# A change to a kernel

A Trainium2 kernel in raw Bass. Each change is traced through the code before it is run; then its result is given, and at the end why.

## The inputs

From the reference program:

~~~python
D_MODEL = 1024
BATCH = 1
SEQ = 512
DEPTH = 2
A_HEADS = 4
A_HEAD_DIM = 64
A_WIDTH = A_HEADS * 2 * A_HEAD_DIM
Q_BLOCK = 128
B_WIDTH = 512
B_GROUPS = 4
B_GROUP_DIM = B_WIDTH // B_GROUPS
B_CHUNK = 128
C_HEADS = 8
C_HEAD_DIM = 64
C_WIDTH = C_HEADS * C_HEAD_DIM
C_PATTERNS = ((128, 1), (512, 4), (2048, 16))
C_BLOCK = 128
N_BRANCH = 3
BRANCH_WIDTH = 512
IN_COLS = 4 * A_WIDTH + 3 * B_WIDTH + 4 * C_WIDTH + N_BRANCH * D_MODEL
ROPE_THETA = 500000.0
ROPE_FRAC = 4
EPS = 1e-6
HEAD_DIM = 64
GROUP_HEADS = 4
GROUP_WIDTH = GROUP_HEADS * HEAD_DIM
N_GROUPS = 4
MIX_WIDTH = N_GROUPS * GROUP_WIDTH
BLOCK = 128
NEG_INF = -1e30
FOX_H = GROUP_HEADS
FOX_BIAS_INIT = 3.0
MLA_H = GROUP_HEADS
MLA_Q_RANK = D_MODEL // 4
MLA_KV_RANK = D_MODEL // 8
MLA_NOPE = HEAD_DIM
MLA_ROPE = HEAD_DIM // 2
MLA_V = HEAD_DIM
ROPE_THETA_2 = 10000.0
SB_H = GROUP_HEADS
SWA_H = GROUP_HEADS
SWA_KV_H = 2
WINDOW = 128
D_FF = ((8 * D_MODEL + 767) // 768) * 256
ALPHA = (2.0 * DEPTH) ** 0.25
def setup_inputs(seed=0):
    out = dict(first_inputs(seed))
    for name, value in second_inputs(seed + 1).items():
        if name != "x":
            out[name + "_2"] = value
    return out
def setup_inputs(seed=0):
    import zlib
    import numpy as np
    out = dict(_drawn_inputs(seed))
    spreads = {}
    factors = {'lam_k1': 2.705,
     'lam_q2': 2.928,
     'subln_g': 3.949,
     'sgu_ln_g': 7.19,
     'sgu_ln_b': 8.0,
     'fox_b_f_2': 64.0,
     'mla_g_q_2': 8.0,
     'mla_g_kv_2': 7.242,
     'swa_sinks_2': 7.216,
     'mix_g_2': 5.257}
    for name, (base, spread) in spreads.items():
        noise = np.random.default_rng([zlib.crc32(name.encode()), seed]).standard_normal(out[name].shape)
        drawn = base * np.exp(spread * noise) if base else spread * noise
        out[name] = __import__('jax').numpy.asarray(drawn.astype(out[name].dtype))
    for name, factor in factors.items():
        out[name] = (out[name] * factor).astype(out[name].dtype)
    return out
~~~

## The kernel

This version passes the check below. Parts that the changes do not touch are left out, as marked.

~~~python
import math
from contextlib import ExitStack
import concourse.bass as bass
from concourse import mybir
F32 = mybir.dt.float32
F32R = mybir.dt.float32r
I32 = mybir.dt.int32
ALU = mybir.AluOpType
ACT = mybir.ActivationFunctionType
AX = mybir.AxisListType
DEPTH = 2
SEQ = 512
D = 1024
P = 128
NB = SEQ // P
KD = D // P
UNIT = 1024
RAW = 4
AHEAD = 2
EPS = 1e-6
LN_EPS = 1e-5
ALPHA = (2.0 * DEPTH) ** 0.25
NEG = -(2.0 ** 100)
HD = 64
B1_V = 0
B1_UZ = 4
B1_HEADS = 12
B1_GATE = 44
GATE_TURN = 4
B1_OUT = 80
B1_UNITS = 88
N_ATT = 8
N_A = 4
B2_PACKED = (("wq0",), ("wk",), ("wv",), ("cq0",), ("cq1",), ("wq1",), ("ckv",), ("kr",), ("uq0", "uqr", "uk0", "uv0"), ("sq0",),
             ("uq1", "uk1", "uv1"), ("gates",), ("sk0",), ("sv0",), ("sq1",), ("sk1",), ("sv1",),
             ("fq0",), ("fk0",), ("fv0",), ("fq1",), ("fk1",), ("fv1",))
GATES_AT = B2_PACKED.index(("gates",))
B2_RING = B2_PACKED[:GATES_AT] + B2_PACKED[GATES_AT + 1:]
B2_TILES = tuple(name for unit in B2_RING for name in unit)
B2_KT = {"uq0": 2, "uq1": 2, "uqr": 2, "uk0": 1, "uk1": 1, "uv0": 1, "uv1": 1}
B2_WO = len(B2_RING)
MIX_TILES = ((len(B2_TILES) + 1) // 2, len(B2_TILES) // 2)
FF_PARTS = (12, 10)
FF_FIRST = (0, FF_PARTS[0])
B2_FFN = B2_WO + 8
B2_PART = (B2_FFN, B2_FFN + 3 * FF_PARTS[0])
B2_UNITS = B2_FFN + 3 * sum(FF_PARTS)
C_IDENT, C_ONES, C_NTRI, C_NONES, C_ROPE1, C_ROPE2, C_UPPER = (P * i for i in range(7))
C_SEL = 7 * P
C_INV = C_SEL + 4 * P
C_KEEP = C_INV + 8
M_CAUSAL, M_STRICT = 0, P
M_MULT = 2 * P
M_WIDTH = M_MULT + SEQ
P1_NORM, P1_SUBLN, P1_LAM, P1_INIT, P1_KEEP = 0, 8, 9, 9 + 4 * HD, 10 + 4 * HD
P1_COLS = 11 + 4 * HD
P2_GQ, P2_GKV, P2_MIX, P2_BF, P2_SINK = 0, 2, 3, 11, 12
P2_GIN, P2_BIN, P2_G1, P2_B1 = 16, 24, 32, 40
P2_COLS = 48
COLS = max(P1_COLS, P2_COLS)
ROWP = 2048
class Steps:
    def __init__(self, eng, sem):
        self.eng, self.sem, self.n = eng, sem, 0
    def __call__(self, ins):
        ins.then_inc(self.sem, 1)
        self.n += 1
        return self.n
    def wait(self, value=None):
        self.eng.wait_ge(self.sem, self.n if value is None else value)
TOTAL1 = {"unit_done": B1_UNITS, "tile_out0": 20 + 3 * KD, "tile_out1": 20 + 3 * KD, "tok_ready": 3 * (NB - 1), "tok_out": 2 * NB,
          "r_ready": 16, "r_out": 16, "rot_loaded0": 64 * N_ATT, "rot_loaded1": 64 * N_ATT, "qk_ready": 2 * N_ATT, "qk_placed": 96 * N_ATT,
          "scores_ready": 64, "max_ready": 64, "probs_ready": 64, "probs_normed": 32, "t_ready": 48, "t_out": 48,
          "pv_done": 32, "o_out": N_ATT, "sq_ready": N_A, "rs_ready": N_A, "z_ready": 4 + N_ATT, "v_ready": NB,
# ... lines 75 to 81 stand in the diff
          "latent_ready": 3, "gu_ready": 22}
class Counts:
    def __init__(self, names, stage):
        self.names, self.ones, self.twos = names, min(stage, DEPTH), max(stage - DEPTH, 0)
    def __call__(self, sem, value):
        name = self.names.get(sem.num, "")
        return self.ones * TOTAL1.get(name, 0) + self.twos * TOTAL2.get(name, 0) + value
def program(nc, x_in, pos_in, const_in, mask_in, swa_in, rope2_in, col_in, w_in, row1_in,
            row2_in, out):
    ctx = ExitStack()
    with ctx:
        base = nc.sbuf_base
        top = [(base + 31) // 32 * 32]
        addr = {}
        def sb(name, shape, dt=F32, at=None):
            size = 4
            for s in shape[1:]:
                size *= s
            offset = top[0] if at is None else at
            addr[name] = offset
            if at is None:
                top[0] += (size + 31) // 32 * 32
            return nc.alloc_sbuf_tensor_at(name, shape, dt, offset=offset)
        names = {}
        def sem(name):
            made = ctx.enter_context(nc.semaphore(name))
            names[made.num] = name
            return made
        x = sb("x", [P, NB, D])
        h_hi = sb("h_hi", [P, KD, SEQ], F32R)
        h_lo = sb("h_lo", [P, KD, SEQ], F32R)
        raw_w = [sb(f"raw_w{s}", [P, UNIT]) for s in range(RAW)]
        w_lo = [sb(f"w_lo{s}", [P, UNIT], F32R, at=addr[f"raw_w{s}"]) for s in range(RAW)]
        w_hi = [sb(f"w_hi{s}", [P, UNIT], F32R) for s in range(RAW)]
        act_hi = sb("act_hi", [P, 12, SEQ], F32R)
        act_lo = sb("act_lo", [P, 12, SEQ], F32R)
        const = sb("const", [P, C_KEEP])
        ident_r = sb("ident_r", [P, P], F32R)
        sbmask = sb("sbmask", [P, P])
        sbmask_r = sb("sbmask_r", [P, P], F32R, at=addr["sbmask"])
        causal = sb("causal", [P, SEQ])
        mult = sb("mult", [P, SEQ])
        swa = sb("swa", [P, 4, 2 * P])
        cos = sb("cos", [P, SEQ])
        sin = sb("sin", [P, SEQ])
        rowp = sb("rowp", [P, ROWP])
        colp = sb("colp", [P, COLS])
        small = sb("small", [P, 64])
        ext = [sb(f"ext{i}", [P, SEQ]) for i in range(4)]
        junk = sb("junk", [P, D], at=addr["ext0"])
        shared = top[0]
        qs = [sb(f"qs{i}", [P, SEQ]) for i in range(2)]
        ks = [sb(f"ks{i}", [P, SEQ]) for i in range(2)]
        vs = [sb(f"vs{i}", [P, NB, P]) for i in range(2)]
        raw_t = [sb(f"raw_t{i}", [P, SEQ]) for i in range(2)]
        prob = [sb(f"prob{i}", [P, SEQ]) for i in range(2)]
        pn = [sb(f"pn{i}", [P, SEQ]) for i in range(2)]
        pT = [sb(f"pT{i}", [P, SEQ]) for i in range(2)]
        sz = [sb(f"sz{i}", [P, SEQ]) for i in range(2)]
        z_t = sb("z_t", [P, SEQ])
        nrm = sb("nrm", [P, SEQ])
        rope_a = sb("rope_a", [P, SEQ])
        rope_b = sb("rope_b", [P, SEQ])
        ytmp = sb("ytmp", [P, SEQ])
        rot_t = [sb(f"rot_t{i}", [P, SEQ], at=addr["swa"] + 4 * SEQ * i) for i in range(2)]
        hn = [sb(f"hn{tb}", [P, D], at=shared + 4 * D * (tb % 2) + 16 * D * (tb // 2)) for tb in range(NB)]
# ... lines 148 to 173 left out
        k_lo = [[sb(f"k_lo{2 * i + m}", [P, SEQ], F32R, at=at) for m, at in enumerate(pair)]
                for i, pair in enumerate(((addr["ks0"], addr["ks1"]), (addr["rope_b"], addr["const"] + 4 * C_SEL)))]
        q_lo = sb("q_lo", [P, SEQ], F32R, at=addr["qs0"])
        sq_tmp = rope_b
        sq_hi = sb("sq_hi", [P, SEQ], F32R, at=addr["rope_b"])
# ... lines 179 to 205 left out
        small_done = sem("small_done")
        unit_done = sem("unit_done")
        tile_out = [sem(f"tile_out{b}") for b in range(2)]
        tok_ready = sem("tok_ready")
        tok_out = sem("tok_out")
# ... lines 211 to 223 left out
        r_ready = sem("r_ready")
        r_out = sem("r_out")
        rot_loaded = [sem(f"rot_loaded{i}") for i in range(2)]
        rot_cleared = sem("rot_cleared")
        qk_ready = sem("qk_ready")
# ... lines 229 to 256 left out
        gate_in = sem("gate_in")
        key_placed = sem("key_placed")
# ... lines 259 to 301 left out
        def block_of(h, half, tb):
            return h[:, 4 * half:4 * half + 4, tb * P:(tb + 1) * P]
        def by_k(bank):
            return bank[:, :].rearrange("p (k t) -> p k t", t=P)
        def normed(e, tb, half):
            return (NB + 1) * e + tb + 1 + (half if tb == NB - 1 else 0) - 1 if e else tb + 1
        def place(e, tb, half):
            return 2 * NB * e + (2 * tb + half if e else NB * half + tb) + 1
        def entry_transpose(pe, e, tb, src, halves=(0, 1)):
# ... lines 311 to 316 left out
            for half in halves:
                if half and e and tb == NB - 1:
                    pe.wait_ge(norm_in, normed(e, tb, 1))
                for k in range(4):
                    last = nc.tensor.transpose(entry_banks(e, tb)[half][:, k * P:(k + 1) * P],
                                               src[:, (4 * half + k) * P:(4 * half + k + 1) * P], ident)
                last.then_inc(xt_ready, 1)
        def entry_hi(act, e, tb, halves=(0, 1)):
            for half in halves:
                act.wait_ge(xt_ready, place(e, tb, half))
                nc.scalar.activation(block_of(h_hi, half, tb), by_k(entry_banks(e, tb)[half]), ACT.Copy).then_inc(xt_hi, 1)
        def entry_lo(dve, e, tb, halves=(0, 1)):
            for half in halves:
                dve.wait_ge(xt_hi, place(e, tb, half))
                nc.vector.tensor_tensor(block_of(h_lo, half, tb), by_k(entry_banks(e, tb)[half]),
                                        block_of(h_hi, half, tb).bitcast(F32), ALU.subtract).then_inc(xt_lo, 1)
# ... lines 333 to 363 left out
        def tile_part(pe, n, b, before, ks, kt=KD, mov=None, at=0, done=unit_done):
# ... lines 365 to 404 left out
        def tok_unit(pe, n0, j, units, kts, st_hi, st_lo, before, banks=TOK):
            split_wait(pe, n0 + j)
            for tb in range(NB):
                if j == 0 and before:
                    pe.wait_ge(tok_out, before - NB + tb + 1)
                last = tok_block(n0 + j, j, tb, kts, st_hi, st_lo, banks)
                if j == units - 1 and tb < NB - 1:
                    last.then_inc(tok_ready, 1)
# ... lines 413 to 417 left out
        def tok_group_by_block(pe, n0, units, kts, st_hi, st_lo, before, operand, after, banks=TOK):
# ... lines 419 to 423 left out
        def tok_rest_by_block(pe, n0, units, kts, st_hi, st_lo, after, banks=TOK):
            for tb in range(NB):
# ... lines 426 to 431 left out
                if tb < NB - 1:
                    last.then_inc(tok_ready, 1)
                after(tb)
        def tok_wait(dve, before, tb, n_end):
            if tb < NB - 1:
                dve.wait_ge(tok_ready, before + tb + 1)
# ... lines 438 to 483 left out
        def masked_max(bank, mask, to, low):
            return nc.vector.tensor_tensor_reduce(out=to, in0=bank, in1=mask, scale=-1.0, scalar=3.0e38,
# ... lines 486 to 501 left out
        for step in range(STEPS):
            for half in range(2):
                PARTS[step, half], queue = queue[:QUOTA[step][half]], queue[QUOTA[step][half]:]
                ENDS[step, half] = [name for name, k in PARTS[step, half] if k == B2_KT.get(name, KD) - 1]
# ... lines 506 to 509 left out
        for n, unit in enumerate(B2_RING):
            at = 0
            for name in unit:
                WHERE[name] = (n, at)
                at += B2_KT.get(name, KD)
                before = sum(signal is small_done for signal, _ in DONE.values())
                DONE[name] = (unit_done, n + 1) if name == unit[-1] else (small_done, before + 1)
# ... lines 517 to 520 left out
        ROTATE2 = {5: "kr", 6: "qr"}
        GATE_STEP = 13
        rot2 = {"kr": rope_b, "qr": nrm}
# ... lines 524 to 526 left out
        assert len(R1) == TOTAL1["r_out"] and len(R2) == TOTAL2["r_out"]
        assert sum(signal is small_done for signal, _ in DONE.values()) == TOTAL2["small_done"]
# ... lines 529 to 539 left out
        def v_name(a):
            return "wv" if KIND[a] == SWA else f"{PREFIX[KIND[a]]}v{a % 2}"
        def v_of(a):
            return vw_t if KIND[a] == SWA else vs[a % 2]
        def head_of(a, m):
            i = a % 2
            return i + 2 * m if KIND[a] == SWA else 2 * i + m
        def first_key(a, qb):
            return max(0, qb - 1) * P if KIND[a] == SWA else 0
        def u_of(a, qb, m):
            return 8 * SOFTMAX[a] + 2 * qb + m
        def w_of(a, j):
            return 8 * (a - SB0) + 2 * j
        def banks(a, qb):
            if KIND[a] == SB:
                return (S, T)[qb % 2]
            return PT if a == N_ATT - 1 and qb % 2 == 0 else S
        def probs_at(a, qb):
            return sz if KIND[a] == FOX and qb % 2 else prob
        def sb_weights_at(j):
            return pT if j % 2 else (z_t, qr_t)
        def softplus_at(j):
            return pn if j % 2 else (rope_a, ext[3])
        def sums_of(a, j):
            return 6 * (a - SB0) + 2 * j
        WO_BANKS = ((*PT, S[0], R), (*T, O, S[1]))
        TAIL = STEPS - NB - 1
        assert not any(PARTS[step, half] for step in range(TAIL, STEPS) for half in range(2))
        OUT_FILL = {TAIL + 2: 0, TAIL + 3: 1}
        OUT_AT = (ext[0], ext[1], ext[0], ext[1], ext[0], ext[1], ext[3], rope_a)
        def step_before(a, qb, steps=1):
            return divmod(NB * a + qb - steps, NB) if NB * a + qb >= steps else None
        def is_sb(step):
            return step >= 0 and KIND[step // NB] == SB
        mla_scale = (HD + HD // 2) ** -0.5
        def sync_program(sp):
            def load(n):
                r = TURN[n]
                if r >= RAW:
                    sp.wait_ge(unit_done, RING[r - RAW] + 1)
                if n in KR_UNITS:
                    raw = raw_w[r % RAW][:, :].rearrange("p (k c) -> p k c", c=P)
                    gates = stored_at(n) - KR_AT + GATES_AT
                    for unit, cols in ((stored_at(n), slice(32, P)), (gates, slice(0, 32))):
                        sp.dma_start(raw[:, :, cols], w_in[unit, :, :].rearrange("p (k c) -> p k c", c=P)[:, :, cols]) \
                          .then_inc(raw_loaded[r % RAW], 16)
                    return
                sp.dma_start(raw_w[r % RAW][:, :], w_in[stored_at(n), :, :]).then_inc(raw_loaded[r % RAW], 16)
            def load_extra(e, freed):
                sp.wait_ge(unit_done, freed)
                for i in range(2):
                    n = FIRST_OF[e] + i
                    sp.dma_start(raw_of(n), w_in[stored_at(n), :, :]).then_inc(extra_loaded[i], 16)
            sp.dma_start(const[:, 0:2 * P], const_in[:, 0:2 * P]).then_inc(ident_loaded, 16)
            sp.dma_start(colp[:, :], col_in[0, :, :]).then_inc(cols_loaded, 16)
            for tb in range(NB):
                sp.dma_start(x[:, tb, :], x_in[tb * P:(tb + 1) * P, :]).then_inc(x_loaded[tb], 16)
                if tb < 2:
                    load(tb)
            load(2)
            load(3)
            sp.dma_start(cos[:, :].bitcast(I32), pos_in.partition_broadcast(P)).then_inc(pos_loaded, 16)
            sp.dma_start(const[:, C_INV:C_KEEP], const_in[:, C_INV:C_KEEP]).then_inc(inv_loaded, 16)
            sp.dma_start(const[:, 2 * P:C_SEL], const_in[:, 2 * P:C_SEL]).then_inc(params_loaded, 16)
            sp.dma_start(rowp[:, :], row1_in[0, :, :]).then_inc(rows_loaded, 16)
            sp.dma_start(causal[:, SEQ - P:SEQ], mask_in[:, M_CAUSAL:M_CAUSAL + P]).then_inc(masks_loaded, 16)
# ... lines 606 to 614 stand in the diff
                    for which, tile in enumerate("qk"):
                        if head_unit(tile, f) == n:
                            sp.wait_ge(tile_out[n % 2], at(tile_out[n % 2], before1(n) + 1))
                            exchange(rot_t[which], raw_t[which], which, HD, 8)
            def place1(at, n):
                for f in range(N_ATT):
                    for which, tile in enumerate("qk"):
                        if head_unit(tile, f) == n:
                            sp.wait_ge(qk_ready, at(qk_ready, 2 * f + which + 1))
                            for m in range(2):
                                own, other = slice(HD * m, HD * m + HD), slice(HD * (1 - m), HD * (2 - m))
                                dst = (k_two if which else q_two)[f % 2][m]
                                src = dst if which else q_lo
                                sp.dma_start(dst[other, :].bitcast(F32), src[own, :].bitcast(F32)).then_inc(qk_placed, 16)
                                if which:
                                    lo = k_lo[f % 2][m]
                                    sp.dma_start(lo[other, :].bitcast(F32), lo[own, :].bitcast(F32)).then_inc(qk_placed, 16)
            def exchange2(at, n):
                for which, (name, tile) in enumerate((("kr", "kr"), ("qr", "uqr"))):
                    if WHERE[tile][0] == n:
                        t = TILE[tile]
                        sp.wait_ge(tile_out[t % 2], at(tile_out[t % 2], t // 2 + 1))
                        exchange(rot2[name], raw_t[which], which, 32, 16, 0 if which else 32)
                        if which:
                            sp.wait_ge(qk_ready, at(qk_ready, 1))
                            sp.dma_start(z_t[0:32, :], z_t[32:64, :]).then_inc(key_placed, 16)
            for stage in range(2 * DEPTH):
                layer, n0 = stage % DEPTH, first_unit(stage)
                at = Counts(names, stage)
                for n in range(n0 if stage else RAW, first_unit(stage + 1)):
                    if n not in EXTRA:
                        load(n)
                    if stage < DEPTH:
                        if n == n0 + B1_OUT + 3:
                            load_extra(ENTRY1[1] if stage == 0 else ENTRY2[0], n0 + B1_OUT)
                        if n == n0 + B1_HEADS + RAW:
                            sp.wait_ge(rot_cleared, stage + 1)
                        exchange1(at, n - RAW - n0)
                        place1(at, n - RAW - 1 - n0)
                        if n == n0 + PARAMS1:
                            sp.dma_start(colp[:, :], col_in[stage + 1, :, :]).then_inc(cols_loaded, 16)
                            if stage + 1 < DEPTH:
                                sp.dma_start(rowp[:, :], row1_in[stage + 1, :, :]).then_inc(rows_loaded, 16)
                            else:
                                sp.dma_start(const[:, C_SEL:C_INV], const_in[:, C_SEL:C_INV]).then_inc(sel_loaded, 16)
                                sp.dma_start(swa[:, :, :], swa_in.rearrange("p (h c) -> p h c", h=4)).then_inc(swa_loaded, 16)
                                sp.dma_start(gain_row[:, :], row2_in[0, 0, :, 0:D]).then_inc(final_loaded, 16)
                                sp.dma_start(cos[:, :], rope2_in[0, :, :]).then_inc(rope2_loaded, 16)
                                sp.dma_start(sin[:, :], rope2_in[1, :, :]).then_inc(rope2_loaded, 16)
                        continue
                    exchange2(at, n - RAW - n0)
                    if n == n0 + B2_FFN:
                        sp.dma_start(ln_row[:, :], row2_in[layer, 1, :, :]).then_inc(ln_rows_loaded, 16)
                    elif n == n0 + B2_FFN + 2 and stage + 1 < 2 * DEPTH:
                        sp.dma_start(colp[:, :], col_in[stage + 1, :, :]).then_inc(cols_loaded, 16)
                    elif n == n0 + B2_WO + 4:
                        load_extra(ENTRY_FF[layer], n0 + B2_WO + 2)
                    elif n == first_unit(stage + 1) - 4 and stage + 1 < 2 * DEPTH:
                        load_extra(ENTRY2[layer + 1], n0 + B2_PART[1])
                    elif n == n0 + B2_FFN + 6:
                        sp.dma_start(ln_row[:, :], row2_in[layer, 2, :, :]).then_inc(ln_rows_loaded, 16)
            for tb in range(NB - 1):
                sp.wait_ge(final_ready, tb + 1)
                sp.dma_start(out[tb * P:(tb + 1) * P, :], x[:, tb, :]).then_inc(stored, 16)
            sp.wait_ge(final_ready, NB)
            sp.dma_start(out[(NB - 1) * P:NB * P, 0:SEQ], x[:, NB - 1, 0:SEQ]).then_inc(stored, 16)
# ... lines 681 to 711 left out
        def tensor_block1(pe, layer):
            at, n0, e = Counts(names, layer), layer * B1_UNITS, ENTRY1[layer]
            def v_block(j, tb):
# ... lines 715 to 720 left out
                elif j == NB - 1:
                    last.then_inc(tok_ready, 1)
# ... lines 723 to 763 left out
            def mix(g):
                pe.wait_ge(vb_ready, at(vb_ready, 2 * NB))
                if g:
                    pe.wait_ge(r_out, at(r_out, g))
# ... lines 768 to 770 left out
                last.then_inc(r_ready, 1)
            def tile1(n, half):
                tile_part(pe, n0 + n, n % 2, at(tile_out[n % 2], before1(n)), range(4 * half, 4 * half + 4))
            for g in range(4):
                for j in range(2):
                    for half in range(2):
                        tile1(B1_UZ + 2 * g + j, half)
                if g:
                    mix(g - 1)
            def v_transpose(f):
                n = head_unit("v", f)
                pe.wait_ge(tile_out[n % 2], at(tile_out[n % 2], before1(n) + 1))
                pe.wait_ge(r_out, at(r_out, R1["v", f]))
                for b in range(NB):
                    last = nc.tensor.transpose(R[:, b * P:(b + 1) * P], raw_t[0][:, b * P:(b + 1) * P], ident)
                last.then_inc(r_ready, 1)
            def sum_squares(a):
                pe.wait_ge(sq_ready, at(sq_ready, a + 1))
                pe.wait_ge(r_out, at(r_out, R1["sum", a]))
                nc.tensor.matmul(R[:, :], ones_r[:, :], act_hi[:, 9, :], start=True, stop=False)
                nc.tensor.matmul(R[:, :], ones_r[:, :], sq_lo[:, :], start=False, stop=True).then_inc(r_ready, 1)
# ... lines 792 to 815 left out
            def pv(a, qb):
                if qb == 0:
                    pe.wait_ge(r_out, at(r_out, R1["v", a] + 1))
# ... lines 819 to 829 left out
            def fill(a, qb, half):
                if fill_of(a, qb):
                    tile1(head_unit(*fill_of(a, qb)), half)
# ... lines 833 to 849 left out
            def gate_early(step):
                if step in GATE_EARLY:
                    if 0 in GATE_EARLY[step]:
                        pe.wait_ge(r_out, at(r_out, R1["v", LAST] + 1))
# ... lines 854 to 911 left out
            tok_group_by_block(pe, n0 + B1_OUT + 4, 4, KD, mrg_hi, mrg_lo, at(tok_out, NB), (merged, at(merged, 0)), after)
        def scalar_block1(act, st, layer):
# ... lines 914 to 936 left out
            else:
                cast_to(act, n0 + 1)
                for tb in range(NB):
                    act.wait_ge(tok_out, at(tok_out, tb - NB + 1))
# ... lines 941 to 953 left out
            for tb in range(NB):
                if tb < NB - 1:
                    act.wait_ge(tok_ready, at(tok_ready, tb + 1))
# ... lines 957 to 991 left out
            def raw_copy(tile, f):
                n = head_unit(tile, f)
                act.wait_ge(unit_done, n0 + n + 1)
                if tile == "q" and f:
                    act.wait_ge(r_ready, at(r_ready, R1["v", f - 1] + 1))
                elif tile == "k" and f:
                    act.wait_ge(qk_ready, at(qk_ready, 2 * f))
                elif tile == "v":
                    act.wait_ge(qk_ready, at(qk_ready, 2 * f + 1))
                nc.scalar.activation(raw_t[tile == "k"][:, :], PT[n % 2][:, :], ACT.Copy,
                                     scale=HD ** -0.5 if tile == "q" else 1.0).then_inc(tile_out[n % 2], 1)
            def v_copy(f):
                act.wait_ge(r_ready, at(r_ready, R1["v", f] + 1))
                if f >= 2:
                    act.wait_ge(pv_done, at(pv_done, 4 * (f - 1)))
                nc.scalar.activation(vs[f % 2][:, :, :], R[:, :].rearrange("p (b c) -> p b c", c=P), ACT.Copy) \
                  .then_inc(r_out, 1)
# ... lines 1009 to 1021 left out
            def output_rstd(a):
                act.wait_ge(r_ready, at(r_ready, R1["sum", a] + 1))
                nc.scalar.activation(nrm[:, :], R[:, :], ACT.Ln, scale=1.0 / P, bias=EPS).then_inc(r_out, 1)
                act.wait_ge(r_out, at(r_out, R1["sum", a] + 1))
# ... lines 1026 to 1096 left out
        def first_entry(dve, e, n, lam_dots):
# ... lines 1098 to 1101 left out
            def norm_half(tb, half):
                rms_scale(dve, e, tb, slice(SEQ * half, SEQ * (half + 1)), norm_in if half else first_half)
# ... lines 1104 to 1127 left out
        def vector_block1(dve, st, layer):
            at, n0, e = Counts(names, layer), layer * B1_UNITS, ENTRY1[layer]
            def residual(tb, c=1):
                if layer:
                    tok_wait(dve, at(tok_ready, (NB - 1) * (c - 2)), tb, n0)
                    cols = slice(c * SEQ, (c + 1) * SEQ)
                    nc.vector.tensor_tensor(x[:, tb, cols], x[:, tb, cols], TOK[tb][:, :], ALU.add).then_inc(tok_out, 1)
# ... lines 1135 to 1211 left out
            for g in range(4):
# ... lines 1213 to 1220 left out
                dve.wait_ge(r_ready, at(r_ready, g + 1))
                bias = rowp[:, 2 * SEQ + g * P:2 * SEQ + (g + 1) * P].unsqueeze(1).to_broadcast([P, NB, P])
                nc.vector.tensor_tensor(rope_a[:, :].rearrange("p (c t) -> p c t", c=NB),
                                        R[:, :].rearrange("p (c t) -> p c t", c=NB), bias, ALU.add).then_inc(r_out, 1)
                dve.wait_ge(r_out, at(r_out, g + 1))
# ... lines 1226 to 1234 left out
            def rotate(tile, f):
                which = "qk".index(tile)
                dve.wait_ge(rot_loaded[which], at(rot_loaded[which], 64 * (f + 1)))
                two = (k_two if which else q_two)[f % 2]
                if which or f:
                    dve.wait_ge(qk_ready, at(qk_ready, 2 * f + which))
# ... lines 1241 to 1248 left out
                if which:
# ... lines 1250 to 1255 left out
                    last.then_inc(qk_ready, 1)
                else:
                    nc.vector.tensor_tensor(q_lo[:, :], rope_a[:, :], two[0][:, :].bitcast(F32), ALU.subtract) \
                      .then_inc(qk_ready, 1)
# ... lines 1260 to 1358 left out
            for tb in range(NB):
                tok_wait(dve, at(tok_ready, NB - 1), tb, n0 + B1_OUT + 4)
                nc.vector.tensor_tensor(x[:, tb, 0:SEQ], x[:, tb, 0:SEQ], TOK[tb][:, :], ALU.add).then_inc(tok_out, 1)
        def tensor_block2(pe, layer):
# ... lines 1363 to 1374 left out
            def r_free(name):
                if R2[name]:
                    pe.wait_ge(r_out, at(r_out, R2[name]))
            def v_transpose(name):
# ... lines 1379 to 1382 left out
                last.then_inc(r_ready, 1)
            def sum_squares(name, squares):
# ... lines 1385 to 1392 left out
                last.then_inc(r_ready, 1)
            def operands_wait(a):
# ... lines 1395 to 1398 left out
                elif KIND[a] == MLA:
                    pe.wait_ge(qk_ready, at(qk_ready, 2))
                    pe.wait_ge(key_placed, at(key_placed, 16))
# ... lines 1402 to 1420 left out
            def scores(a, qb):
# ... lines 1422 to 1433 left out
                for m in range(2):
# ... lines 1435 to 1438 left out
                    elif kind == MLA:
                        r0 = HD * m + 32 * (a % 2)
                        r = slice(r0, r0 + 32)
                        nc.tensor.matmul(S[m][:, 0:nk], qr_t[r, block_q], z_t[r, 0:nk], start=False, stop=True,
                                         tile_position=(r0, 0)).then_inc(scores_ready, 1)
# ... lines 1444 to 1451 left out
            def v_wait(a):
                pe.wait_ge(r_out, at(r_out, R2[v_name(a)] + 1))
# ... lines 1454 to 1509 left out
            def fill(step, half):
                for name in dict.fromkeys(name for name, k in PARTS[step, half]):
                    part(name, [k for other, k in PARTS[step, half] if other == name])
# ... lines 1513 to 1526 left out
            for step in range(STEPS):
# ... lines 1528 to 1534 left out
                if step in OUT_FILL:
# ... lines 1536 to 1538 left out
                    pe.wait_ge(r_out, at(r_out, R2["fv1"] + 1))
# ... lines 1540 to 1567 left out
            for tb in range(NB):
                if tb == NB - 1:
                    pe.wait_ge(r_out, at(r_out, R2["e7"] + 1))
# ... lines 1571 to 1574 left out
            for tb in range(NB):
                last = tok_block(n0 + B2_WO + 4, 3, tb, KD, act_hi, act_lo, WO_BANKS[0])
                last.then_inc(tok_ready if tb < NB - 1 else unit_done, 1)
# ... lines 1578 to 1584 left out
            for hf in range(2):
# ... lines 1586 to 1593 left out
                for c in range(2):
# ... lines 1595 to 1597 left out
                    if hf and c:
                        tok_group_by_block(pe, at_unit, *args, at(tok_out, NB * g), operand, after_ff)
                    else:
                        tok_group(pe, at_unit, *args, at(tok_out, NB * g), operand)
        def scalar_block2(act, st, layer):
# ... lines 1603 to 1605 left out
            for tb in range(NB):
                if layer == 0:
                    act.wait_ge(tok_out, at(tok_out, tb - NB + 1))
# ... lines 1609 to 1623 left out
            def tile_copy(name):
                t = TILE[name]
                done_wait(name)
                if name == "uv0":
                    act.wait_ge(qk_ready, at(qk_ready, 1))
                elif name == "uv1":
                    act.wait_ge(qk_ready, at(qk_ready, 2))
# ... lines 1631 to 1635 left out
            def v_copy(name):
                act.wait_ge(r_ready, at(r_ready, R2[name] + 1))
# ... lines 1638 to 1641 left out
                nc.scalar.activation(dst, R[:, :].rearrange("p (b c) -> p b c", c=P), ACT.Copy).then_inc(r_out, 1)
            def rstd(name, dst, width):
                act.wait_ge(r_ready, at(r_ready, R2[name] + 1))
                nc.scalar.activation(dst[:, :], (S[1] if name == "e7" else R)[:, :], ACT.Ln, scale=1.0 / width, bias=EPS).then_inc(r_out, 1)
                act.wait_ge(r_out, at(r_out, R2[name] + 1))
# ... lines 1647 to 1702 left out
            def gate_log():
                act.wait_ge(gate_in, at(gate_in, 1))
# ... lines 1705 to 1760 left out
                ln_stat(act, st, LN1[layer], tb)
                if tb < 2:
                    entry_hi(act, ff, tb)
            entry_hi(act, ff, 2)
            entry_hi(act, ff, 3)
            for hf in range(2):
                units, tiles = n0 + B2_PART[hf], FF_PARTS[hf]
                done = [tiles_before + FF_FIRST[hf] for tiles_before in MIX_TILES]
                cast_to(act, units + 3)
                for j in range(tiles):
                    act.wait_ge(unit_done, units + 2 * j + 1)
                    act.wait_ge(tile_out[1], at(tile_out[1], done[1] + j))
                    nc.scalar.activation(nrm[:, :], PT[0][:, :], ACT.Silu).then_inc(tile_out[0], 1)
                    cast_to(act, units + 2 * j + 4)
        def ln_entry(dve, st, e, i, n, residual):
            split_to(dve, n)
            dve.wait_ge(ln_rows_loaded, 16 * (i + 1))
            for tb in range(NB):
                residual(tb)
                gained = ln_gain(st, i, tb)
                if tb == NB - 1:
                    st.wait(gained)
                    for c in range(2):
                        ln_scale(dve, i, tb, slice(SEQ * c, SEQ * (c + 1))).then_inc(norm_in, 1)
                    split_to(dve, n + 1)
                    entry_lo(dve, e, tb - 1)
                    continue
                if tb:
                    entry_lo(dve, e, tb - 1, (0,))
                st.wait(gained)
                ln_scale(dve, i, tb).then_inc(norm_in, 1)
                if tb:
                    entry_lo(dve, e, tb - 1, (1,))
            entry_lo(dve, e, 3)
            split_to(dve, n + 3)
        def residual_sum(dve, before, n_end, c, scale, tb, sums, banks=TOK):
            cols = slice(c * SEQ, (c + 1) * SEQ)
            tok_wait(dve, before, tb, n_end)
            acc = dict(accum_out=small[:, 2 * tb + c:2 * tb + c + 1]) if sums else {}
            nc.vector.scalar_tensor_tensor(out=x[:, tb, cols], in0=x[:, tb, cols], scalar=scale,
                                           in1=banks[tb][:, :], op0=ALU.mult, op1=ALU.add, **acc).then_inc(tok_out, 1)
        def centre(dve, done, tb):
            dve.wait_ge(tok_out, done)
            nc.vector.tensor_scalar(small[:, 52 + tb:53 + tb], small[:, 2 * tb:2 * tb + 1],
                                    small[:, 2 * tb + 1:2 * tb + 2], -1.0 / D, ALU.add, ALU.mult).then_inc(ln_centre, 1)
        def last_down(dve, layer):
            at, n_end, g = Counts(names, DEPTH + layer), first_unit(DEPTH + layer + 1), 5
            def one(tb):
                residual_sum(dve, at(tok_ready, (NB - 1) * g), n_end, 1, 1.0, tb, True)
                centre(dve, at(tok_out, NB * g + tb + 1), tb)
                dve.wait_ge(ln_centre, NB * LN2[layer] + tb + 1)
            return one
        def vector_block2(dve, st, layer):
            at, n0, e, ff = Counts(names, DEPTH + layer), first_unit(DEPTH + layer), ENTRY2[layer], ENTRY_FF[layer]
            def last_out(tb):
                tok_wait(dve, at(tok_ready, -(NB - 1)), tb, n0)
                nc.vector.tensor_tensor(x[:, tb, SEQ:D], x[:, tb, SEQ:D], TOK[tb][:, :], ALU.add).then_inc(tok_out, 1)
            if layer == 0:
                dve.wait_ge(final_loaded, 16)
                rms_entry(dve, e, n0, last_out)
            else:
                ln_entry(dve, st, e, LN2[layer - 1], n0, last_down(dve, layer - 1))
            dve.wait_ge(cols_loaded, 16 * (DEPTH + layer + 1))
            if layer == 0:
                dve.wait_ge(sel_loaded, 16)
                st(nc.vector.tensor_copy(sel_r[:, :], const[:, C_SEL:C_SEL + 4 * P]))
# ... lines 1827 to 1832 stand in the diff
            def row_max(a, qb, m):
                u, c = u_of(a, qb, m), 2 * qb + m
                nm = small[:, 24 + c:25 + c]
                nk = (qb + 1) * P - first_key(a, qb)
                dve.wait_ge(scores_ready, at(scores_ready, u + 1))
                if u >= 2:
                    dve.wait_ge(probs_normed, at(probs_normed, u // 2 - (KIND[a] == FOX and not is_sb(NB * a + qb - 1))))
                if (a, qb) == (SB0 + 2, 0):
                    dve.wait_ge(sb_sp, at(sb_sp, TOTAL2["sb_sp"]))
                elif (a, qb) == (SB0 + 2, 1):
                    dve.wait_ge(sb_cum, at(sb_cum, TOTAL2["sb_cum"]))
                mask = swa[:, head_of(a, m), 2 * P - nk:2 * P] if KIND[a] == SWA else causal[:, SEQ - nk:SEQ]
                top_ = masked_max(banks(a, qb)[m][:, 0:nk], mask, probs_at(a, qb)[m][:, 0:nk], nm)
                if KIND[a] != SWA:
                    top_.then_inc(max_ready, 1)
                    return
                st.wait(st(top_))
                h = head_of(a, m)
                nc.vector.tensor_tensor(nm, nm, small[:, 48 + h:49 + h], ALU.min).then_inc(max_ready, 1)
            def normalise(a, qb):
                u, nk = u_of(a, qb, 0), (qb + 1) * P - first_key(a, qb)
                l, r = small[:, 32 + 2 * qb:34 + 2 * qb], small[:, 40:42]
                dve.wait_ge(probs_ready, at(probs_ready, u + 2))
                if NB * a + qb > TAIL:
                    dve.wait_ge(probs_normed, at(probs_normed, u // 2))
                if KIND[a] == SWA:
                    st.wait(st(nc.vector.tensor_tensor(l, l, small[:, 44:46], ALU.add)))
                st.wait(st(nc.vector.reciprocal(r, l)))
                if u:
                    dve.wait_ge(t_ready, at(t_ready, u))
                if (a, qb) == (SB0 + 2, 0):
                    dve.wait_ge(sb_cum, at(sb_cum, TOTAL2["sb_cum"]))
                st.wait(st(nc.vector.tensor_scalar(pn[0][:, 0:nk], probs_at(a, qb)[0][:, 0:nk], small[:, 40:41], None, ALU.mult)))
# ... lines 1866 to 1872 stand in the diff
                nc.vector.tensor_tensor(dst[:, :], rope_a[:, :], rot[:, :], ALU.add).then_inc(qk_ready, 1)
            def scaled_split(src, gain, rs, i, ready, count):
                st.wait(st(nc.vector.scalar_tensor_tensor(out=ytmp[:, :], in0=src[:, :], scalar=gain, in1=rs[:, :],
                                                          op0=ALU.mult, op1=ALU.mult)))
                st.wait(st(nc.vector.tensor_copy(act_hi[:, i, :], ytmp[:, :])))
                nc.vector.tensor_tensor(act_lo[:, i, :], ytmp[:, :], act_hi[:, i, :].bitcast(F32), ALU.subtract) \
                  .then_inc(ready, 1)
                dve.wait_ge(ready, at(ready, count))
            def query_latents(i):
                scaled_split(cq_t[i], colp[:, P2_GQ + i:P2_GQ + i + 1], sz[0], 8 + i, latent_ready, 1 + i)
            def group_norm(t):
                if t % 2 == 0:
                    dve.wait_ge(rs_ready, at(rs_ready, SQUARES[f"e{t + 1}"]))
                scaled_split(OUT_AT[t], colp[:, P2_MIX + t:P2_MIX + t + 1], nrm, t, y_ready, t + 1)
            def gate_logits():
                t = TILE["kr"]
                dve.wait_ge(tile_out[t % 2], at(tile_out[t % 2], t // 2 + 1))
                nc.vector.tensor_scalar(sz[0][0:4, :], raw_t[0][0:4, :], colp[0:4, P2_BF:P2_BF + 1], -1.0,
                                        ALU.add, ALU.mult).then_inc(gate_in, 1)
            def gate_sums():
                dve.wait_ge(gate_ln, at(gate_ln, 1))
                y = sz[0][0:4, :]
                st.wait(st(nc.vector.scalar_tensor_tensor(out=y, in0=y, scalar=0.0, in1=sz[1][0:4, :],
                                                          op0=ALU.max, op1=ALU.add)))
                cum = sz[1][0:4, :]
                st.wait(st(nc.vector.tensor_tensor_scan(cum, y, y, 0.0, ALU.add, ALU.bypass)))
                st.wait(st(nc.vector.tensor_scalar(cum_r[:, :], const[:, C_NTRI:C_NTRI + SEQ], 0.0, None, ALU.mult)))
                st.wait(st(nc.vector.tensor_copy(cum_r[0:4, :], cum)))
                nc.vector.tensor_tensor(cum_r[32:36, :], cum, cum_r[0:4, :].bitcast(F32), ALU.subtract) \
                  .then_inc(gate_ready, 1)
            def sb_softplus_sum(a, j):
                lo, w = (NB - 1 - j) * P, w_of(a, j)
                if w >= 4:
                    dve.wait_ge(sb_cum, at(sb_cum, w - 2))
                elif w == 2:
                    dve.wait_ge(t_ready, at(t_ready, u_of(SB0 - 1, NB - 1, 1) + 1))
                for m in range(2):
                    dve.wait_ge(sb_ln, at(sb_ln, w + m + 1))
                    nc.vector.scalar_tensor_tensor(out=softplus_at(j)[m][:, lo:SEQ], in0=banks(a, j)[m][:, lo:SEQ], scalar=0.0,
                                                   in1=prob[m][:, lo:SEQ], op0=ALU.max, op1=ALU.add).then_inc(sb_sp, 1)
            def sb_clear():
                for m in range(2):
                    st(nc.vector.memset(sz[m][:, :], 0.0))
                st.wait()
            def sb_add(a, j):
                lo, w = (NB - 1 - j) * P, w_of(a, j)
                for m in range(2):
                    dve.wait_ge(sb_sp, at(sb_sp, w + m + 1))
                    dve.wait_ge(sb_cum, at(sb_cum, w + m + 1))
                    nc.vector.tensor_tensor(sz[m][:, lo:SEQ], sz[m][:, lo:SEQ], softplus_at(j)[m][:, lo:SEQ], ALU.add) \
                      .then_inc(sb_sum, 1)
                dve.wait_ge(sb_sum, at(sb_sum, sums_of(a, j) + 2))
            def add_squares(name, a, b):
                dve.wait_ge(sq_parts, at(sq_parts, TWO_SQUARES[name]))
                nc.vector.tensor_tensor(a[:, :], a[:, :], b[:, :], ALU.add).then_inc(sq_ready, 1)
            def add_and_split(name):
                dve.wait_ge(sq_parts, at(sq_parts, TWO_SQUARES[name]))
                st.wait(st(nc.vector.tensor_tensor(nrm[:, :], nrm[:, :], sq_tmp[:, :], ALU.add)))
                st.wait(st(nc.vector.tensor_copy(sq_hi[:, :], nrm[:, :])))
                nc.vector.tensor_tensor(sq_lo[:, :], nrm[:, :], sq_hi[:, :].bitcast(F32), ALU.subtract).then_inc(sq_ready, 1)
            def next_split(name):
                if DONE[name][0] is unit_done:
                    split_to(dve, n0 + WHERE[name][0] + 3)
            for name in FIRST:
                next_split(name)
            for step in range(STEPS):
# ... lines 1939 to 1969 left out
                elif ROTATE2.get(step - 1) == "qr":
                    rotate("qr", 1, qr_t)
# ... lines 1972 to 1998 left out
            def last_mix(tb):
                residual_sum(dve, at(tok_ready, NB - 1), n0 + B2_WO + 8, 1, ALPHA, tb, True, WO_BANKS[1])
                centre(dve, at(tok_out, NB + tb + 1), tb)
                dve.wait_ge(ln_centre, NB * LN1[layer] + tb + 1)
            for tb in range(NB):
                residual_sum(dve, at(tok_ready, 0), n0 + B2_WO + 5, 0, ALPHA, tb, True, WO_BANKS[0])
            ln_entry(dve, st, ff, LN1[layer], n0 + B2_FFN, last_mix)
            for hf in range(2):
# ... lines 2007 to 2019 left out
                for c in range(2 - hf):
                    g, end = 2 + 2 * hf + c, units + 2 * tiles + tiles // 2 * (c + 1)
                    split_to(dve, end + 1)
                    for tb in range(NB):
                        dve.wait_ge(tok_out, at(tok_out, NB * g))
                        residual_sum(dve, at(tok_ready, (NB - 1) * g), end, c, 1.0 if hf else ALPHA, tb, hf == 1)
# ... lines 2026 to 2132 left out
def _constants(np):
# ... lines 2134 to 2140 left out
    for at, width, half in ((C_ROPE1, HD, HD // 8), (C_ROPE2, 32, 16)):
        for p in range(P):
            d = p % width
            if d < half:
                c[p + half, at + p] = -1
            elif d < 2 * half:
                c[p - half, at + p] = 1
# ... lines 2148 to 2214 left out
~~~

## The check

Each version is built for the chip and then run in the instruction-level simulator with its race detector on. The run must end, and the outputs must be finite and agree with the reference within bounds. A version can fail by a data race, a semaphore race, a deadlock, NaN or inf, wrong values, a read of memory that it has not written, or a refusal by the build. The simulator fills memory that was never written with NaN and refuses most reads of bytes that still belong to an earlier tile.

## Change 1, to the kernel above

~~~diff
--- before.py
+++ after.py
@@ -75,7 +75,7 @@
           "vb_ready": 2 * NB, "y_ready": 12, "merged": KD, "stat_ready": 1, "lam_exp": 2,
           "sq_parts": N_A}
 TOTAL2 = {"unit_done": B2_UNITS, "tile_out0": MIX_TILES[0] + 22, "tile_out1": MIX_TILES[1] + 22,
-          "tok_ready": 6 * (NB - 1), "tok_out": 6 * NB, "small_done": 5, "r_ready": 13, "r_out": 13, "rot_loaded0": 128, "rot_loaded1": 128, "gate_in": 1, "key_placed": 16, "qk_ready": 2,
+          "tok_ready": 6 * (NB - 1), "tok_out": 6 * NB, "small_done": 5, "r_ready": 13, "r_out": 13, "rot_loaded0": 96, "rot_loaded1": 128, "gate_in": 1, "key_placed": 16, "qk_ready": 2,
           "scores_ready": 48, "max_ready": 48, "probs_ready": 48, "probs_normed": 24, "t_ready": 48, "t_out": 48,
           "pv_done": 32, "o_out": 8, "sq_ready": 6, "sq_parts": 5, "rs_ready": 6, "y_ready": 8, "sb_scores": 16,
           "sb_ln": 16, "sb_sp": 16, "sb_cum": 16, "sb_sum": 12, "sb_prob": 16, "gate_ln": 1, "gate_ready": 1,
@@ -606,9 +606,8 @@
             sp.dma_start(mult[:, :], mask_in[:, M_MULT:M_MULT + SEQ]).then_inc(masks_loaded, 16)
             sp.dma_start(sbmask[:, :], mask_in[:, M_STRICT:M_STRICT + P]).then_inc(masks_loaded, 16)
             def exchange(dst, src, which, width, half, first=0):
-                for r in range(0, P, width):
-                    r0 = max(r, first)
-                    for to, of in ((r, r0 + half), (r + half, r0)):
+                for r in range(first, P, width):
+                    for to, of in ((r, r + half), (r + half, r)):
                         sp.dma_start(dst[to:to + half, :], src[of:of + half, :]).then_inc(rot_loaded[which], 16)
             def exchange1(at, n):
                 for f in range(N_ATT):
@@ -1827,6 +1826,7 @@
                 dve.wait_ge(rope2_loaded, 32)
                 st.wait(st(nc.vector.tensor_reduce(rot_sign, rope2, AX.X, ALU.add)))
                 st(nc.vector.tensor_scalar(sin[:, :], sin[:, :], rot_sign, -1.0, ALU.mult, ALU.mult))
+            st(nc.vector.memset(rope_b[0:32, :], 0.0))
             for h in range(4):
                 st(nc.vector.tensor_scalar(small[:, 48 + h:49 + h], colp[:, P2_SINK + h:P2_SINK + h + 1], -1.0, None, ALU.mult))
             st.wait()
@@ -1866,7 +1866,7 @@
                 nc.vector.tensor_scalar(pn[1][:, 0:nk], probs_at(a, qb)[1][:, 0:nk], small[:, 41:42], None, ALU.mult) \
                   .then_inc(probs_normed, 1)
             def rotate(name, buf, dst):
-                dve.wait_ge(rot_loaded[buf], at(rot_loaded[buf], 128))
+                dve.wait_ge(rot_loaded[buf], at(rot_loaded[buf], 128 if name == "qr" else 96))
                 rot = rot2[name]
                 st(nc.vector.tensor_tensor(rope_a[:, :], raw_t[buf][:, :], cos[:, :], ALU.mult))
                 st.wait(st(nc.vector.tensor_tensor(rot[:, :], rot[:, :], sin[:, :], ALU.mult)))
~~~

### Trace

1. The diff in order:
   - `TOTAL2["rot_loaded0"]` goes from 128 to 96.
   - `exchange` starts its loop at `first`, drops `r0`, and copies within each block.
   - `vector_block2` gains `memset(rope_b[0:32, :], 0.0)` through `st`.
   - `rotate` waits for 128 when the name is "qr", else 96.

2. `exchange` in block 1 is called with width 64, half 8, first 0. The loop gives r = 0 and 64. Each trip copies rows r+8..r+16 to r..r+8 and the reverse, so four DMAs of 16 make 64. That is what `rot_loaded[which], 64 * (f + 1)` expects, and `64 * N_ATT` is unchanged.

3. `exchange` for "kr" uses width 32, half 16, first 32. Before, r = 0, 32, 64, 96 gave eight DMAs, 128; r = 0 wrote rows 0:16 from 48:64 and rows 16:32 from 32:48. Now r = 32, 64, 96 give six DMAs, 96. For "qr", first is 0, so r = 0, 32, 64, 96 give eight DMAs, 128. `which` is 0 for "kr" and 1 for "qr", so the new totals 96 and 128 match.

4. Waits in `rotate`: on the first block-2 layer the base is 2·512 = 1024, so "kr" waits for 1120. On the second layer the base is 1024 + 96 = 1120 and the wait is 1216. Each equals every increment issued up to then, so no partial DMA completion can satisfy it. The Trainium skill's DMA page says only the full sixteen per DMA means landed; here all six must be full. The "kr" call itself is left out; `rotate("qr", 1, qr_t)` is printed with buffer 1.

5. Are rows 0:32 of the "kr" result needed? Tile kr holds gate columns in 0:32 (`(gates, slice(0, 32))`), and `gate_logits` reads `raw_t[0][0:4, :]`, not the rotated result. After `qk_ready` reaches 1, SP runs `dma_start(z_t[0:32, :], z_t[32:64, :])`, and MLA scores wait for `key_placed` 16 before reading z_t at r0 = 0, 32, 64, 96. So whatever the rotation leaves in z_t rows 0:32 is overwritten. Rows 32:128 get the same sources as before.

6. Could rows 0:32 of `rope_b` be unwritten or NaN when `rot[:, :] * sin` reads all 128 rows? The memset writes them under the same name and `st.wait()` follows. In between, `sq_tmp` is `rope_b` and `sq_hi` lies at the same address, so `add_and_split` may overwrite the zeros with rounded squares. Those are finite, and by step 5 their value is immaterial. On layer 1 the memset also replaces earlier contents harmlessly.

7. Does the memset collide with earlier users of `rope_b`? Before layer 0 these include `k_lo[1][0]` for odd heads. The score matmuls that read it precede the block-1 output matmuls on PE, and MATMULs complete in program order; DVE has waited for `tok_ready` of those outputs in `last_out`. The placement DMAs were consumed before those scores. Before layer 1 the squares of the previous block were summed on PE ahead of the FFN, which `last_down` waits on. `hn` tiles span shared+0..8192 and shared+16384..24576 while `rope_b` begins at shared+38912, so no overlap. Aliases of the extra weight buffers and ACT's last uses stand in left-out lines.

8. Later writers: ACT's write of `sq_tmp` follows cq1, unit 4 of the ring. Printed entry code splits to `n+3`; the `next_split` calls that go further follow the memset's `st.wait()`. On that reading PE, and then ACT, come after the memset. The exact bound in `split_to` is left out.

9. Do removed DMA writes take an ordering away? DVE's in-place multiply over rows 0:32 formerly followed DMAs that waited on kr's `tile_out`. The remaining six DMAs wait on the same signal and DVE waits for all of them, so the multiply keeps the same predecessors for reads by PE of `sq_hi`.

10. Operand check: a VectorE memset on SBUF, 32 partitions from partition 0, fp32, is aligned. `st` counts its own increments and the following waits take the new `n`.

11. Weighing: counts agree, the dropped rows are dead, and finiteness is kept. The riskiest access is the memset against unseen aliases of `rope_b`; the printed `st.wait()` and the tok waits before it close the visible cases. The forecast is a pass.

Verdict before the run: it passes the check (chance of passing: 83 in 100).

### Result

The version passed the check. It also gave the right result on a Trainium2 chip.

## Why change 1 passed

A near version read memory that it had not written, or went out of bounds:

~~~text
RuntimeError: Attempt to read data for sbuf tensor rope_b_102 (id: 59) accessed memory that's potentially conflicting with
  - k_lo2_144 (line 104, 
~~~

From that version to this one:

~~~diff
--- before.py
+++ after.py
@@ -1827,4 +1827,5 @@
                 st.wait(st(nc.vector.tensor_reduce(rot_sign, rope2, AX.X, ALU.add)))
                 st(nc.vector.tensor_scalar(sin[:, :], sin[:, :], rot_sign, -1.0, ALU.mult, ALU.mult))
+            st(nc.vector.memset(rope_b[0:32, :], 0.0))
             for h in range(4):
                 st(nc.vector.tensor_scalar(small[:, 48 + h:49 + h], colp[:, P2_SINK + h:P2_SINK + h + 1], -1.0, None, ALU.mult))
~~~

`rotate` multiplies `rot[:, :]` by `sin[:, :]` over all 128 partitions, and for "kr" `rot` is `rope_b`. With `first` 32 the new loop fills only rows 32:128, in six DMAs. The old loop's r = 0 trip also wrote rows 0:16 and 16:32; those two DMAs were what gave rows 0:32 to `rope_b`.

Those bytes had another owner. `k_lo` of odd heads, `[1][0]`, is allocated at `addr["rope_b"]` under the name `k_lo2`, and block 1 writes it. The near version lacks only `st(nc.vector.memset(rope_b[0:32, :], 0.0))`. Its message refuses a read of `rope_b` because of `k_lo2`, and the memset of rows 0:32 alone cures it. The message does not print the instruction, but the "kr" multiply is the full-height read that the shortened `exchange` feeds. The memset rewrites exactly those rows under `rope_b`, and `st.wait()` follows it.

The deciding rule is the check's: most reads of bytes that still belong to an earlier tile are refused, the "kr" multiply's among them. The value is immaterial: MLA scores wait for `key_placed`, and that DMA replaces `z_t[0:32, :]` with `z_t[32:64, :]`. The counts agree: six DMAs of 16 make 96, so the waits are 1024 + 96 = 1120 and 1120 + 96 = 1216.

The trace in hindsight. The forecast was right. Step 6 decided it: the memset "writes them under the same name" before the full-height read.

Step 6 is false where it lets `add_and_split` overwrite the zeros because "Those are finite". Bytes last written as `sq_hi` would be refused when read as `rope_b`, finite or not; the check tests ownership. The pass shows that no such write still stands in those rows when the multiply reads them.

Step 4 said that the "kr" call is left out; step 5 took that call's target, `z_t`, for granted. Step 7 left ACT's last uses open, and step 8 rested on `split_to` and the unprinted ACT code. The pass settles these for the simulator's run, and the chip gave the right result. The remaining recounts hold: 64, 96, 128, 1120, 1216 and `rope_b` at shared+38912.

To carry over. When a change drops DMA writes into part of a buffer that shares its address with another tile, check that every row of a later full-height read is still written under the reader's name, even where the result is discarded.
